# A change to a kernel

A Trainium2 kernel in Tile. Each change is traced through the code before it is run; then its result is given, and at the end why.

## The inputs

From the reference program:

~~~python
D_MODEL = 1024
BATCH = 1
SEQ = 256
DEPTH = 1
CHUNK = 64
Q_BLOCK = 128
SB_HEADS = 8
SB_HEAD_DIM = 64
SB_WIDTH = SB_HEADS * SB_HEAD_DIM
RW_HEADS = 8
RW_HEAD_DIM = 64
RW_WIDTH = RW_HEADS * RW_HEAD_DIM
W_LORA = 64
A_LORA = 64
G_LORA = 128
GN_EPS = RW_HEAD_DIM * 1e-5
N_BRANCH = 2
SB_COLS = 3 * SB_WIDTH
RW_COLS = 3 * RW_WIDTH + W_LORA + A_LORA + G_LORA
GATE_COLS = N_BRANCH * D_MODEL
IN_COLS = SB_COLS + RW_COLS + GATE_COLS
D_FF = ((8 * D_MODEL + 3 * 256 - 1) // (3 * 256)) * 256
RMS_EPS = 1e-6
MEM_LEN = 256
ATT_WIDTH = D_MODEL // 2
HEAD_DIM = 64
N_ATT_HEADS = ATT_WIDTH // HEAD_DIM
CONV_WIDTH = D_MODEL - ATT_WIDTH
CONV_K = 3
DILATED_PATTERNS = ((128, 1), (512, 4), (2048, 16))
N_MEM_HEADS = 4
MEM_HEAD_DIM = D_MODEL // N_MEM_HEADS
D_FF_2 = 4 * D_MODEL
NORM_EPS = 1e-6
NEG_INF = -1e30
IN_COLS_2 = 3 * ATT_WIDTH + 3 * CONV_WIDTH
_drawn_inputs = setup_inputs
def setup_inputs(seed=0):
    out = dict(first_inputs(seed))
    for name, value in second_inputs(seed + 1).items():
        if name != "x":
            out[name + "_2"] = value
    return out
def setup_inputs(seed=0):
    import zlib
    import numpy as np
    out = dict(_drawn_inputs(seed))
    spreads = {}
    factors = {'lnx_b': 4.558,
     'g_mix_2': 6.088,
     'g_attn_out_2': 8.0,
     'g_conv_out_2': 8.0,
     'g_xattn_2': 8.0,
     'g_mem_2': 8.0,
     'g_mlp_2': 7.439,
     'g_final_2': 2.725}
    for name, (base, spread) in spreads.items():
        noise = np.random.default_rng([zlib.crc32(name.encode()), seed]).standard_normal(out[name].shape)
        drawn = base * np.exp(spread * noise) if base else spread * noise
        out[name] = __import__('jax').numpy.asarray(drawn.astype(out[name].dtype))
    for name, factor in factors.items():
        out[name] = (out[name] * factor).astype(out[name].dtype)
    return out
~~~

## The kernel

This version passes the check below. Parts that the changes do not touch are left out, as marked.

~~~python
import math
from contextlib import ExitStack
import concourse.bass as bass
import concourse.tile as tile
from concourse import mybir
from concourse._compat import with_exitstack
F32 = mybir.dt.float32
F32R = mybir.dt.float32r
BF16 = mybir.dt.bfloat16
AF = mybir.ActivationFunctionType
ALU = mybir.AluOpType
AX = mybir.AxisListType
PSUM = bass.MemoryType.PSUM
DRAM = bass.MemoryType.DRAM
P = 128
T = 256
D = 1024
KC = D // P
# ... lines 19 to 24 stand in the diff
CH = 64
FF = 2816
NEG = -1e30
EPS = 1e-6
GN_EPS = HD * 1e-5
VECS = [
    ("norm_mix_pre", 8), ("b_gate", 16), ("mu_rw", 14), ("a0", 4), ("k_k", 4), ("k_a", 4),
    ("r_k", 4), ("lnx_w", 4), ("lnx_b", 4), ("norm_mix_post", 8), ("norm_ffn_pre", 8),
    ("norm_ffn_post", 8), ("g_mix_2", 8), ("conv_w_2", 12), ("g_attn_out_2", 4),
    ("g_conv_out_2", 4), ("g_xattn_2", 8), ("g_mem_2", 8), ("g_mlp_2", 8), ("g_final_2", 8),
]
VOFF = {}
_o = 0
for _n, _c in VECS:
    VOFF[_n] = _o
# ... lines 40 to 46 stand in the diff
COFF = {}
_o = 0
for _n, _c in CONSTS:
    COFF[_n] = (_o, _c)
    _o += _c
NCST = _o
NRES = COFF["eyeT"][0]
# ... lines 54 to 68 left out
class Net:
    def __init__(self, ctx, tc, io, dbg=None):
        self.tc, self.nc, self.io = tc, tc.nc, io
        self.dbg = dbg
        self.last_table = None
        self.queue, self.ready = [], []
        nc = self.nc
        pool = lambda name, bufs=1, **k: ctx.enter_context(tc.tile_pool(name=name, bufs=bufs, **k))
        self.keep = pool("keep")
# ... lines 78 to 89 stand in the diff
    def load_c(self, pool, name):
        o, w = COFF[name]
        t = pool.tile([P, w], F32, name=name)
        self.nc.scalar.dma_start(t, self.io["cst"][:, o:o + w])
        return t
    def v(self, name, i):
        o = VOFF[name] + i
        return self.vec[:, o:o + 1]
# ... lines 98 to 111 left out
    def plan(self, *items):
        for name, groups in items:
            per = -(-(WEIGHTS[name][0] // P) // KS)
            self.queue += [(name, g * per + b) for g in groups for b in range(per)]
    def fetch(self, ahead):
        while self.queue and len(self.ready) < ahead:
            name, i = self.queue.pop(0)
            self.ready.append((name, i, self.slab(name, i)))
    def slab(self, name, i):
# ... lines 121 to 123 left out
        raw = self.pr.tile([P, SW], F32, tag="wraw", name="wraw")
        hi = self.ph.tile([P, SW], F32R, tag="whi", name="whi")
        lo = self.pl.tile([P, SW], F32R, tag="wlo", name="wlo")
        nc.sync.dma_start(raw[:, :w], self.io[name][off:off + P * w].rearrange("(p n) -> p n", p=P))
# ... lines 128 to 132 left out
    def group(self, name, g, xh, xl, tok=False):
        per = -(-(WEIGHTS[name][0] // P) // KS)
        ps = self.pmm.tile([P, 2, T], F32, tag="mm", name="mm")
        for b in range(per):
            self.fetch(AHEAD)
            which, i, (hi, lo, k0, m) = self.ready.pop(0)
            assert (which, i) == (name, g * per + b), (which, i, name, g, b)
            for c in range(2):
                cc = slice(c * P, (c + 1) * P)
                for k in range(m):
                    for t, (w, a) in enumerate(((hi, xh), (hi, xl), (lo, xh))):
                        first = b == 0 and c == 0 and k == 0 and t == 0
                        last = b == per - 1 and c == 1 and k == m - 1 and t == 2
                        if tok:
                            lhsT, rhs = a[:, k0 + k, cc], w[:, k, :]
                        else:
                            lhsT, rhs = w[:, k, cc], a[:, k0 + k, :]
# ... lines 150 to 157 stand in the diff
        self.nc.scalar.copy(hi, src)
        self.nc.vector.tensor_sub(lo, src, hi.bitcast(F32))
    def rstd(self, pool, src, width, tag):
        acc = None
        for s in src:
# ... lines 163 to 180 stand in the diff
        return r
# ... lines 182 to 188 stand in the diff
        for s in src:
            acc = self.sumsq(pool, s, acc)
        self.nc.vector.tensor_add(acc[:, 0, :], acc[:, 0, :], acc[:, 1, :])
# ... lines 192 to 198 stand in the diff
            self.split(h, hi[:, 2 * i:2 * i + 2, :], lo[:, 2 * i:2 * i + 2, :])
def pairs(t):
    return [t[:, i:i + 2, :] for i in range(0, t.shape[1], 2)]
@with_exitstack
def network(ctx, tc, io, out, dbg=None):
    nc = tc.nc
    n = Net(ctx, tc, io, dbg)
    keep = n.keep
    nc.scalar.dma_start(n.vec, io["vec"])
    nc.scalar.dma_start(n.cst, io["cst"][:, :NRES])
    eps = keep.tile([P, 4], F32, name="eps")
    nc.vector.memset(eps[:, 0:1], EPS)
    nc.vector.memset(eps[:, 1:2], 1.0)
    nc.vector.memset(eps[:, 2:3], GN_EPS)
    nc.vector.memset(eps[:, 3:4], 10.0 * math.log(2.0))
# ... lines 214 to 220 stand in the diff
    for g in range(FF // 256):
        n.plan(("w_ffn_gate", [g]), ("w_ffn_up", [g]))
# ... lines 223 to 229 stand in the diff
    with ExitStack() as mid:
        mem = mid.enter_context(tc.tile_pool(name="mem", bufs=1, reuse_waits="tile"))
        kT = mem.tile([P, KC, T], F32, name="kT")
        vm = mem.tile([P, 2, D], F32, name="vm")
        kv = memory(n, mem, tmp, kT, vm)
        branch_add(n, tmp, mem, "w_o", n.xh, n.xl, "norm_mix_post")
        n.dump("x1", n.x.rearrange("p j c -> p (j c)"))
        kv(0, 1, 2)
        ffn(n, tmp)
        kv(3, 4, 5)
        hybrid(n, tmp)
# ... lines 241 to 251 stand in the diff
            return s4.tile([P, *(shape or (NP, T))], F32, tag="s4", name=name)
        def B(name, *shape):
            return b4.tile([P, *(shape or (NP, T))], F32, tag="b4", name=name)
        xin = [S("x0"), S("x1")]
        for i in range(4):
            nc.sync.dma_start(xin[i // 2][:, 2 * (i % 2):2 * (i % 2) + 2, :].rearrange("p c t -> p (c t)"),
                              n.io["x"][:, i * 512:(i + 1) * 512])
        nc.scalar.dma_start(n.vec, n.io["vec"])
        nc.scalar.dma_start(n.cst, n.io["cst"][:, :NRES])
        lg = S("lg", 2, 512)
        lora, gup = lg[:, 0, :], lg[:, 1, :]
        nc.scalar.dma_start(lora, n.io["lora"])
        nc.scalar.dma_start(gup, n.io["g_up"])
        wx = S("wx", 2, 512)
        w0b = wx[:, 0, :]
        nc.scalar.dma_start(w0b, n.io["w0"].rearrange("(o f) -> o f", o=1).to_broadcast([P, 512]))
        xs = wx[:, 1, :].rearrange("p (c t) -> p c t", c=2)
        n.table("natural_log_exp_and_others")
        xp = pairs(xin[0]) + pairs(xin[1])
        r = n.rstd(tmp, xp, D, "rs")
        n.normed(tmp, xp, r, "norm_mix_pre", n.xh, n.xl)
        omu = one.tile([P, 14], F32, name="omu")
        o = VOFF["mu_rw"]
        nc.vector.tensor_scalar(omu, n.vec[:, o:o + 14], -1.0, 1.0, op0=ALU.mult, op1=ALU.add)
        pad = [one.tile([P, 2, T + 1], F32, name=f"pad{i}") for i in range(2)]
        for t in pad:
# ... lines 278 to 286 left out
        shifted(0, xs, 0)
        kf = S("k")
        shifted(1, kf, 0)
        shifted(2, kf, 2)
        n.table("sigmoid_and_others")
        n.act(xs[0:64, 0, :], xs[0:64, 0, :], AF.Tanh)
        sg = S("sg", 2, 512)
# ... lines 294 to 300 stand in the diff
        for i in range(2):
            ps = n.ax("apre")
            for c in range(2):
                j = 2 * i + c
                n.mm(ps[:, c * T:(c + 1) * T], lora[64:128, j * P:(j + 1) * P], xs[64:128, 0, :],
                     start=c == 0)
                n.act(aT[:, j, :], ps[:, c * T:(c + 1) * T], AF.Sigmoid, bias=n.v("a0", j))
        n.act(xs[:, 1, :], xs[:, 1, :], AF.Sigmoid)
        gT = S("g")
        for i in range(2):
            ps = n.ax("gpre")
            for c in range(2):
                j = 2 * i + c
                n.mm(ps[:, c * T:(c + 1) * T], gup[:, j * P:(j + 1) * P], xs[:, 1, :], start=c == 0)
            nc.scalar.copy(gT[:, 2 * i:2 * i + 2, :], ps.rearrange("p (c t) -> p c t", c=2))
        n.table("natural_log_exp_and_others")
        lam = -math.exp(-0.5)
        EP = S("EP", 4 * NP, CH + 1)
        nc.vector.memset(EP[:, :, 0:1], 1.0)
        EN = S("EN")
        for i in range(2):
            ps = n.ax("cum")
            for c in range(2):
# ... lines 324 to 330 stand in the diff
                  scale=-lam)
        c16 = lambda t: t.rearrange("p j (c s) -> p (j c) s", s=CH)
        e5 = lambda e, h: e.rearrange("p (j h c) s -> p j h c s", h=2, c=2)[:, :, h]
        f5 = lambda t, h: t.rearrange("p j (h c s) -> p j h c s", h=2, s=CH)[:, :, h]
        Pex, Pin, Pend = EP[:, :, 0:CH], EP[:, :, 1:CH + 1], EP[:, :, CH:CH + 1]
        DP = one.tile([P, 2, NP, CH], F32, name="DP")
        for c in range(2):
            pe = EP.rearrange("p (j c) s -> p j c s", c=4)[:, :, 1 + c, CH:CH + 1]
            e64 = n.c("eye64").rearrange("p (o s) -> p o s", o=1).to_broadcast([P, NP, CH])
            nc.vector.tensor_mul(DP[:, c, :, :], e64, pe.to_broadcast([P, NP, CH]))
        kk = S("kk")
        for j in range(NP):
# ... lines 343 to 352 stand in the diff
            nc.vector.tensor_mul(kk[:, 2 * i:2 * i + 2, :], kk[:, 2 * i:2 * i + 2, :], cl)
        AR = [S(f"AR{h}", NP, 2, P) for h in range(2)]
        for h in range(2):
            nc.vector.tensor_mul(AR[h][:, :, 0, :].rearrange("p j (c s) -> p j c s", c=2),
                                 f5(kk, h), e5(Pex, h))
        nc.vector.tensor_mul(kk, kk, aT)
        nc.vector.tensor_mul(kk, kk, EN)
# ... lines 360 to 367 left out
        be, ke = S("be"), S("ke")
        pend = Pend.to_broadcast([P, 4 * NP, CH])
        nc.vector.tensor_mul(c16(be), c16(bt), pend)
        nc.vector.tensor_mul(c16(ke), c16(kap), pend)
        RX = [S(f"R{h}", NP, 2, P) for h in range(2)]
        BK = [S(f"BK{h}", NP, 2, P) for h in range(2)]
        for h in range(2):
            for q in range(2):
                ps = n.ax("tr")
                for i in range(2):
                    for k, src in enumerate((be, ke)):
                        nc.tensor.transpose(ps[:, (2 * i + k) * P:(2 * i + k + 1) * P],
                                            src[:, 2 * q + i, h * P:(h + 1) * P], n.c("ident"))
                nc.scalar.copy(BK[h][:, 2 * q:2 * q + 2, :, :],
                               ps.rearrange("p (i k s) -> p i k s", i=2, k=2))
            ps = n.ax("tr")
# ... lines 384 to 390 stand in the diff
            nc.vector.tensor_mul(AR[h][:, :, 1, :].rearrange("p j (c s) -> p j c s", c=2),
                                 f5(rT, h), e5(Pin, h))
        shifted(5, vT, 0)
        shifted(6, vT, 2)
        Vt = S("Vt", 2, NP, P)
        for h in range(2):
            ps = n.ax("tr")
            for j in range(NP):
                nc.tensor.transpose(ps[:, j * P:(j + 1) * P], vT[:, j, h * P:(h + 1) * P],
                                    n.c("ident"))
            nc.scalar.copy(Vt[:, h, :, :], ps.rearrange("p (j s) -> p j s", j=NP))
        bon = S("bon")
        for j in range(NP):
            nc.vector.scalar_tensor_tensor(bon[:, j, :], rT[:, j, :], n.v("r_k", j), k2[:, j, :],
                                           op0=ALU.mult, op1=ALU.mult)
        gb = S("gb")
        for i in range(2):
            ps = n.ax("bonus")
            n.mm(ps, n.c("blk"), bon[:, 2 * i:2 * i + 2, :])
            nc.vector.tensor_mul(gb[:, 2 * i:2 * i + 2, :], ps.rearrange("p (c t) -> p c t", c=2),
                                 vT[:, 2 * i:2 * i + 2, :])
        for j in range(NP):
            nc.vector.scalar_tensor_tensor(gb[:, j, :], gb[:, j, :], n.v("lnx_b", j), gT[:, j, :],
                                           op0=ALU.add, op1=ALU.mult)
            nc.scalar.activation(gT[:, j, :], gT[:, j, :], AF.Copy, scale=n.v("lnx_w", j))
        gw = gT
        M = [S(f"M{h}", NH, P) for h in range(2)]
        G = [S(f"G{h}", NH, P) for h in range(2)]
        Y0 = S("Y0")
        scrM = dr.tile([2, NH, 4, 32, 32], F32, name="scrM")
        for h in range(2):
            for j in range(NP):
                psn = n.ax("nv")
                for r_ in range(2):
                    rr = slice(64 * r_, 64 * r_ + 64)
                    ar = AR[h][rr, j, :, :].rearrange("p a s -> p (a s)")
                    ps = n.ax("mgnh")
                    n.mm(ps[:, :T], bt[rr, j, h * P:(h + 1) * P], ar)
# ... lines 429 to 435 stand in the diff
                    n.mm(psn[rr, P:2 * P], vs, nh[:, 1, :], start=False)
                nc.scalar.copy(RX[h][:, j, 1, :], psn[:, 0:P])
                nc.scalar.copy(Y0[:, j, h * P:(h + 1) * P], psn[:, P:2 * P])
        qs, ks, vs_ = B("qs"), B("ks"), B("vs", 2, 512)
        for g in range(2):
            ps = n.group("w_sb", g, n.xh, n.xl)
            nc.scalar.activation(qs[:, 2 * g:2 * g + 2, :], ps, AF.Copy, scale=HD ** -0.5)
# ... lines 443 to 451 left out
                nc.sync.dma_start(scrM[h, :, b, :, :].rearrange("u i t -> i u t"), M[h][bb, :, bb])
        Q = S("Q", 32, 32)
        qf = Q.rearrange("p i t -> p (i t)")
        for e in range(2):
            nc.sync.dma_start(qf[64 * e:64 * e + 64], scrM.rearrange("h u b i t -> (h u b) (i t)"))
        nc.vector.memset(qf[:, 0:1024:33], 1.0)
        Ti = one.tile([P, 16, 32], F32, name="Ti")
# ... lines 459 to 465 stand in the diff
        scrT = dr.tile([2, NH, 4, 32, 32], F32, name="scrT")
        sT = scrT.rearrange("h u b (e i) t -> e (h u b) (i t)", e=2)
        for e in range(2):
            nc.sync.dma_start(sT[e], Ti[64 * e:64 * e + 64].rearrange("p c t -> p (c t)"))
        TT = [S(f"TT{h}", NH, P) for h in range(2)]
        low = n.c("low32").rearrange("p (o c) -> p o c", o=1).to_broadcast([P, NH, P])
        for h in range(2):
            nc.gpsimd.memset(TT[h], 0.0)
            for b in range(4):
# ... lines 475 to 481 stand in the diff
        nc.scalar.copy(sbm, sbf)
        idb = one.tile([P, P], BF16, name="idb")
        nc.scalar.copy(idb, n.c("ident"))
# ... lines 485 to 511 stand in the diff
        Sd = [one.tile([P, NP, P], F32, name=f"Sd{c}") for c in range(3)]
        Ac = [one.tile([P, NP, P], F32, name=f"Ac{c}") for c in range(2)]
        for t in (*Sd, *Ac):
            nc.gpsimd.memset(t, 0.0)
        RH = S("RH")
        def solve(h):
            X = S(f"X{h}", NP, 2, P)
            for q in range(2):
                px = n.ax("px")
                for i in range(4):
                    u = 4 * q + i
# ... lines 523 to 534 stand in the diff
                src = px.rearrange("p (j r a s) -> p j r a s", j=2, r=2, a=2)
                for i in range(2):
                    for r_ in range(2):
                        (nc.scalar.copy if r_ else nc.vector.tensor_copy)(
                            X[:, 2 * q + i, :, 64 * r_:64 * r_ + 64], src[:, i, r_])
            pg = n.ax("pg")
            py = n.ax("pgu")
            for j in range(NP):
                for r_ in range(2):
                    rr = slice(64 * r_, 64 * r_ + 64)
                    g = G[h][:, 2 * j + r_, :]
                    n.mm(pg[rr, j * P:(j + 1) * P], X[:, j, 0, rr], g, start=j == 0)
                    n.mm(py[rr, j * P:(j + 1) * P], X[:, j, 1, rr], g, start=j == 0)
            hh = slice(h * P, (h + 1) * P)
            nc.vector.tensor_sub(RH[:, :, hh], AR[h][:, :, 1, :],
                                 pg.rearrange("p (j s) -> p j s", j=NP))
            nc.vector.tensor_add(Y0[:, :, hh], py.rearrange("p (j s) -> p j s", j=NP), Y0[:, :, hh])
            return X
        def state(c, X, prev):
            h, cc = c // 2, slice(CH * (c % 2), CH * (c % 2) + CH)
            if prev is not None:
                pa = n.ax("pa")
                for j in range(NP):
                    n.mm(pa[:, j * P:(j + 1) * P], X[cc, j, 0, :], BK[h][cc, j, 0, :], start=j == 0)
                for r_ in range(2):
# ... lines 560 to 563 left out
            pb = n.ax("pb")
            for j in range(NP):
                o = pb[:, j * P:(j + 1) * P]
                n.mm(o, BK[h][cc, j, 1, :], Vt[cc, h, j, :], start=j == 0)
                n.mm(o, BK[h][cc, j, 0, :], X[cc, j, 1, :], start=False)
            if prev is not None:
                for j in range(NP):
                    n.mm(pb[:, j * P:(j + 1) * P], Ac[c - 1][:, j, :], prev[:, j, :], start=False)
# ... lines 572 to 574 left out
                    Sd[c][rr, :, rr], pb[rr, :].rearrange("p (j s) -> p j s", j=NP)[:, :, rr])
            return Sd[c]
        def outputs(h):
            cs = [c for c in (2 * h, 2 * h + 1) if c > 0]
            ps = n.ax("ys")
            w = len(cs) * CH
            tt = slice(cs[0] * CH, (h + 1) * P)
            for j in range(NP):
                for i, c in enumerate(cs):
                    n.mm(ps[:, j * w + i * CH:j * w + (i + 1) * CH], Sd[c - 1][:, j, :],
                         RH[:, j, c * CH:(c + 1) * CH], start=j == 0 and i == 0)
            nc.vector.tensor_add(Y0[:, :, tt], ps[:, :NP * w].rearrange("p (j s) -> p j s", j=NP),
                                 Y0[:, :, tt])
        X0 = solve(0)
        s1 = state(0, X0, None)
        s2 = state(1, X0, s1)
        outputs(0)
        X1 = solve(1)
        state(2, X1, s2)
        outputs(1)
        n.dump("Y", Y0.rearrange("p j c -> p (j c)"))
# ... lines 596 to 604 left out
        gates(0)
        gates(1)
        n.table("sigmoid_and_others")
        sig(0)
        sig(1)
        for g in range(4):
            ps = n.group("w_sb_out", g, sh, sl)
            o = gr[g // 2][:, 2 * (g % 2):2 * (g % 2) + 2, :]
# ... lines 613 to 620 stand in the diff
            n.mm(ps, n.c("blk"), Y0[:, ii, :])
# ... lines 622 to 632 stand in the diff
            nc.vector.tensor_mul(yi, yi, gw[:, ii, :])
            nc.vector.tensor_add(yi, yi, gb[:, ii, :])
            n.split(yi, oh[:, ii, :], ol[:, ii, :])
        n.dump("o_rw", yc.rearrange("p j c -> p (j c)"))
        gates(2)
        gates(3)
        n.table("sigmoid_and_others")
        sig(2)
        sig(3)
        n.table("natural_log_exp_and_others")
# ... lines 643 to 649 stand in the diff
def branch_add(n, tmp, pool, w, hi, lo, gname):
    nc = n.nc
    f = pool.tile([P, KC, T], F32, tag="f", name="f")
    acc = None
    for g in range(4):
        ps = n.group(w, g, hi, lo)
        acc = n.sumsq(tmp, ps, acc)
        for c in range(2):
            nc.scalar.activation(f[:, 2 * g + c, :], ps[:, c, :], AF.Copy, scale=n.v(gname, 2 * g + c))
    r = n.rstd_of(tmp, acc, D, "rs").rearrange("p (o t) -> p o t", o=1).to_broadcast([P, 2, T])
# ... lines 660 to 666 left out
def ffn(n, tmp):
    nc, tc = n.nc, n.tc
    with tc.tile_pool(name="ffn", bufs=1, reuse_waits="tile") as pool:
        r = n.rstd(tmp, pairs(n.x), D, "rs")
        n.normed(tmp, pairs(n.x), r, "norm_ffn_pre", n.xh, n.xl)
        n.table("silu_and_others")
        fh = pool.tile([P, FF // P, T], F32R, name="fh")
# ... lines 674 to 683 stand in the diff
        branch_add(n, tmp, pool, "w_ffn_down", fh, fl, "norm_ffn_post")
    n.dump("x2", n.x.rearrange("p j c -> p (j c)"))
def memory(n, mem, tmp, kT, vm):
    nc = n.nc
    m = mem.tile([P, KC, T], F32, tag="f", name="mraw")
    nc.scalar.dma_start(m.rearrange("p c t -> p (c t)"), n.io["mem"])
    mh = mem.tile([P, KC, T], F32R, name="memh")
# ... lines 691 to 701 left out
def hybrid(n, tmp):
    nc, tc = n.nc, n.tc
    with ExitStack() as ctx:
        pool = ctx.enter_context(tc.tile_pool(name="hyb", bufs=1, reuse_waits="tile"))
# ... lines 706 to 719 left out
        at = pool.tile([P, NP, T], F32, name="at")
        dil = n.load_c(pool, "dil").rearrange("p (h s) -> p h s", h=2)
        for j in range(NP):
            po = n.ax("po")
            for r_ in range(2):
                rr = slice(64 * r_, 64 * r_ + 64)
                pz = n.ax("pz")
                n.mm(pz[:, 0:P], q[rr, j, 0:P], k[rr, j, 0:P])
                n.mm(pz[:, P:P + T], q[rr, j, P:T], k[rr, j, :], start=False)
                sc = tmp.tile([P, 384], F32, tag="t15", name="sc", bufs=5)
                st = tmp.tile([P, 8], F32, tag="st", name="st", bufs=4)
                w = tmp.tile([P, 384], F32, tag="t15", name="w", bufs=5)
                for h, cols in enumerate((slice(0, P), slice(P, P + T))):
                    nc.vector.tensor_tensor_reduce(
                        sc[:, cols], pz[:, cols], dil[:, h, :P * (h + 1)], 1.0, -NEG,
# ... lines 735 to 741 left out
                pt = n.ax("pt")
                nc.tensor.transpose(pt[:, 0:P], w[:, 0:P], n.c("ident"))
                nc.tensor.transpose(pt[:, P:T], w[:, P:T], n.c("ident"))
                nc.tensor.transpose(pt[:, T:T + P], w[:, T:T + P], n.c("ident"))
                wt = tmp.tile([P, 384], F32, tag="t15", name="wt2", bufs=5)
                nc.scalar.copy(wt, pt[:, :384])
                hc = slice((2 * j + r_) * 64, (2 * j + r_) * 64 + 64)
                n.mm(po[rr, 0:T], v[:, 0, hc], wt[:, 0:T])
                n.mm(po[rr, P:T], v[:, 1, hc], wt[:, T:384], start=False)
            nc.vector.tensor_copy(at[:, j, :], po[:, :T])
# ... lines 752 to 782 left out
def cross(n, tmp, kT, vm):
    nc, tc = n.nc, n.tc
    with ExitStack() as ctx:
        pool = ctx.enter_context(tc.tile_pool(name="xat", bufs=1, reuse_waits="tile"))
        acc = n.scaled(tmp, pairs(n.x), "g_xattn_2", n.xh, n.xl)
        pr = n.ax("rtok")
        for t in range(2):
            n.mm(pr[:, t:t + 1], acc[:, t * P:(t + 1) * P], n.ones[:, 0:1], start=t == 0)
        rt = pool.tile([P, 4], F32, name="rt")
        n.act(rt[:, 0:2], pr[:, 0:2], AF.Ln, bias=n.eps, scale=1.0 / D)
        n.act(rt[:, 0:2], rt[:, 0:2], AF.Exp, scale=-0.5)
        nc.vector.tensor_scalar(rt[:, 2:4], rt[:, 0:2], -1.0, None, op0=ALU.mult)
        oh = pool.tile([P, KC, T], F32R, name="xoh")
        ol = pool.tile([P, KC, T], F32R, name="xol")
        for h in range(4):
            q = pool.tile([P, 2, T], F32, tag="xq", name="xq", bufs=2)
            ps = n.group("w_q_mem_2", h, n.xh, n.xl)
            nc.scalar.activation(q, ps, AF.Copy, scale=-1.0 / 16.0)
            pz = n.ax("pz")
            for t in range(2):
                for c in range(2):
# ... lines 804 to 810 stand in the diff
            for t in range(2):
                n.act(w[:, t, :], pz[:, t * T:(t + 1) * T], AF.Exp, scale=rt[:, 2 + t:3 + t],
                      bias=st[:, t:t + 1],
                      accum_out=st[:, 2 + t:3 + t])
            nc.vector.reciprocal(st[:, 4:6], st[:, 2:4])
            for t in range(2):
                nc.vector.tensor_scalar(w[:, t, :], w[:, t, :], st[:, 4 + t:5 + t], None,
                                        op0=ALU.mult)
            pt = n.ax("pt")
            for s in range(2):
# ... lines 821 to 834 stand in the diff
    n.dump("x4", n.x.rearrange("p j c -> p (j c)"))
def mlp(n, tmp, out):
    nc, tc = n.nc, n.tc
    with ExitStack() as ctx:
        pool = ctx.enter_context(tc.tile_pool(name="mlp", bufs=1, reuse_waits="tile"))
# ... lines 840 to 846 stand in the diff
        ah = pool.tile([P, 32, T], F32R, name="ah")
# ... lines 848 to 856 stand in the diff
        y = pool.tile([P, KC, T], F32, name="y")
        acc = None
# ... lines 859 to 865 stand in the diff
            for c in range(2):
                nc.scalar.activation(y[:, 2 * g + c, :], t[:, c, :], AF.Copy,
                                     scale=n.v("g_final_2", 2 * g + c))
        r = n.rstd_of(tmp, acc, D, "rs").rearrange("p (o t) -> p o t", o=1).to_broadcast([P, 2, T])
        o = out.rearrange("(c p) t -> p c t", p=P)
        for i in range(0, KC, 2):
            nc.vector.tensor_mul(y[:, i:i + 2, :], y[:, i:i + 2, :], r)
            (nc.sync if i % 4 else nc.scalar).dma_start(o[:, i:i + 2, :], y[:, i:i + 2, :])
def constants():
    import numpy as np
    i = np.arange(P)
    f = np.float32
    c = {}
# ... lines 879 to 885 stand in the diff
    c["suffix"] = np.where(i[:, None] >= i[None, :], f(-1), f(0))
    c["negones"] = np.full((P, P), -1, f)
    tri = np.where(i[:, None] < i[None, :], f(0), f(NEG))
    c["sbmask"] = np.concatenate([tri, np.zeros((P, P), f), tri], 1)
    e = np.zeros((2, 16, 32), f)
    for a in range(2):
# ... lines 892 to 894 left out
    c["low32"] = (same & (i[:, None] // 32 != i[None, :] // 32)).astype(f)
# ... lines 896 to 898 left out
    n = ((t - s <= 128).astype(int) + ((t - s) % 4 == 0) + ((t - s) % 16 == 0)) * (s <= t)
    b = np.where(n > 0, -np.log(np.maximum(n, 1)), -NEG).astype(f)
    c["dil"] = b.reshape(2, P, T).transpose(1, 0, 2).reshape(P, 512)
    return np.ascontiguousarray(np.concatenate([c[k].reshape(P, w) for k, w in CONSTS], 1))
def arrays_of(inputs):
    import numpy as np
    g = {k: np.asarray(v) for k, v in inputs.items()}
# ... lines 906 to 914 left out
    a["vec"] = np.ascontiguousarray(np.concatenate([vecs[k].reshape(c, P).T for k, c in VECS], 1))
    a["cst"] = constants()
    a["lora"] = np.ascontiguousarray(np.concatenate([g["w_up"][0], g["a_up"][0]], 0))
    a["g_up"] = np.ascontiguousarray(g["g_up"][0])
    a["w0"] = np.ascontiguousarray(g["w0"][0])
# ... lines 920 to 933 left out
def kernel(**inputs):
# ... lines 935 to 938 left out
    arrays, io = {}, {}
    for name, a in arrays_of(inputs).items():
        arrays[f"in_{name}"] = a
        io[name] = nc.dram_tensor(f"in_{name}", a.shape, mybir.dt.from_np(a.dtype), kind="ExternalInput").ap()
    out = nc.dram_tensor("out_0", (D, T), F32, kind="ExternalOutput").ap()
    with tile.TileContext(nc) as tc:
        network(tc, io, out)
    r = run_bass_kernel_spmd(nc, [arrays], core_ids=[0])
    return np.ascontiguousarray(r.results[0]["out_0"].T).reshape(1, T, D)
~~~

## The check

Each version is built for the chip and then run in the instruction-level simulator with its race detector on. The run must end, and the outputs must be finite and agree with the reference within bounds. A version can fail by a data race, a semaphore race, a deadlock, NaN or inf, wrong values, a read of memory that it has not written, or a refusal by the build. The simulator fills memory that was never written with NaN and refuses most reads of bytes that still belong to an earlier tile. Tile gives a tile its slot at its first write; tiles of one tag take their slots in the order in which the code first writes them, while other ready work may be reordered; a deadlock over slots is found when the kernel is built.

## Change 1, to the kernel above

~~~diff
--- before.py
+++ after.py
@@ -19,6 +19,7 @@
 KS = 4
 SW = KS * 256
 AHEAD = 3
+T2 = 4
 HD = 64
 NH = 8
 NP = NH // 2
@@ -40,7 +41,7 @@
     _o += _c
 NVEC = _o
 CONSTS = [
-    ("ident", 128), ("blk", 128), ("tri", 128), ("wmask", 256),
+    ("ident", 128), ("blk", 128), ("wmask", 256),
     ("suffix", 128), ("negones", 128), ("low32", 128), ("eye64", 64),
     ("eyeT", 512), ("sbmask", 384), ("dil", 512),
 ]
@@ -78,12 +79,14 @@
         self.pr = pool("wraw", 3)
         self.ph = pool("whi", 4)
         self.pl = pool("wlo", 4)
-        self.pmm = pool("pmm", 3, space=PSUM)
-        self.pax = pool("pax", 5, space=PSUM)
         self.cst = self.keep.tile([P, NRES], F32, name="cst")
         self.vec = self.keep.tile([P, NVEC], F32, name="vec")
         self.xh = self.keep.tile([P, KC, T], F32R, name="xh")
         self.xl = self.keep.tile([P, KC, T], F32R, name="xl")
+    def psum(self, ctx, **bufs):
+        for k, b in bufs.items():
+            p = ctx.enter_context(self.tc.tile_pool(name=k, bufs=b, space=PSUM, reuse_waits="tile"))
+            setattr(self, "p" + k, p)
     def c(self, name):
         o, n = COFF[name]
         return self.cst[:, o:o + n]
@@ -150,8 +153,10 @@
                         self.nc.tensor.matmul(ps[:, c, :], lhsT, rhs, start=first, stop=last,
                                               skip_group_check=True)
         return ps
-    def ax(self, name="ax"):
+    def ax(self, name):
         return self.pax.tile([P, 512], F32, tag="ax", name=name)
+    def sx(self, name):
+        return self.psx.tile([P, 512], F32, tag="sx", name=name)
     def mm(self, out, lhsT, rhs, start=True, stop=True):
         self.nc.tensor.matmul(out, lhsT, rhs, start=start, stop=stop, skip_group_check=True)
     def split(self, src, hi, lo):
@@ -163,18 +168,18 @@
             acc = self.sumsq(pool, s, acc)
         return self.rstd_of(pool, acc, width, tag)
     def sumsq(self, pool, s, acc):
-        sq = pool.tile([P, 2, T], F32, tag="t2", name="sq", bufs=7)
+        sq = pool.tile([P, 2, T], F32, tag="t2", name="sq", bufs=T2)
         self.nc.scalar.activation(sq, s, AF.Square)
         if acc is None:
             return sq
-        a2 = pool.tile([P, 2, T], F32, tag="t2", name="sqa", bufs=7)
+        a2 = pool.tile([P, 2, T], F32, tag="t2", name="sqa", bufs=T2)
         self.nc.vector.tensor_add(a2, acc, sq)
         return a2
     def rstd_of(self, pool, acc, width, tag):
         ps = self.ax("ssum")
         self.nc.vector.tensor_add(acc[:, 0, :], acc[:, 0, :], acc[:, 1, :])
         self.mm(ps[:, :T], self.ones, acc[:, 0, :])
-        lg = pool.tile([P, T], F32, tag="t1", name="lg", bufs=6)
+        lg = pool.tile([P, T], F32, tag="t1", name="lg", bufs=1)
         r = pool.tile([P, T], F32, tag=tag, name=tag)
         self.act(lg, ps[:, :T], AF.Ln, bias=self.eps, scale=1.0 / width)
         self.act(r, lg, AF.Exp, scale=-0.5)
@@ -182,7 +187,7 @@
     def scaled(self, pool, src, gname, hi, lo):
         acc = None
         for i, s in enumerate(src):
-            h = pool.tile([P, 2, T], F32, tag="t2", name="nh", bufs=7)
+            h = pool.tile([P, 2, T], F32, tag="t2", name="nh", bufs=T2)
             for j in range(2):
                 self.nc.scalar.activation(h[:, j, :], s[:, j, :], AF.Copy, scale=self.v(gname, 2 * i + j))
             self.split(h, hi[:, 2 * i:2 * i + 2, :], lo[:, 2 * i:2 * i + 2, :])
@@ -192,7 +197,7 @@
         return acc[:, 0, :]
     def normed(self, pool, src, r, gname, hi, lo):
         for i, s in enumerate(src):
-            h = pool.tile([P, 2, T], F32, tag="t2", name="nh", bufs=7)
+            h = pool.tile([P, 2, T], F32, tag="t2", name="nh", bufs=T2)
             for j in range(2):
                 self.nc.vector.scalar_tensor_tensor(
                     h[:, j, :], s[:, j, :], self.v(gname, 2 * i + j), r, op0=ALU.mult, op1=ALU.mult)
@@ -214,7 +219,6 @@
     n.ones = keep.tile([P, P], F32, name="ones")
     nc.vector.memset(n.ones, 1.0)
     n.eps, n.one, n.gneps, n.kkb = (eps[:, i:i + 1] for i in range(4))
-    tmp = ctx.enter_context(tc.tile_pool(name="tmp", bufs=1))
     n.plan(("w_rw", range(7)), ("w_sb", range(6)), ("w_gate", range(4)), ("w_sb_out", range(4)),
            ("w_gate", range(4, 8)), ("w_rw_out", range(4)), ("w_o", range(4)),
            ("w_kv_mem_2", range(3)))
@@ -223,7 +227,9 @@
     n.plan(("w_ffn_down", range(4)), ("w_kv_mem_2", range(3, 6)), ("w_in_2", range(12)),
            ("w_out_2", range(4)), ("w_kv_mem_2", range(6, 8)), ("w_q_mem_2", range(4)),
            ("w_o_mem_2", range(4)), ("w_up_2", range(16)), ("w_down_2", range(4)))
-    first(n, tmp)
+    first(n)
+    tmp = ctx.enter_context(tc.tile_pool(name="tmp", bufs=1, reuse_waits="tile"))
+    n.psum(ctx, mm=4, ax=4)
     res = ctx.enter_context(tc.tile_pool(name="res", bufs=1, reuse_waits="tile"))
     n.x = res.tile([P, KC, T], F32, name="x")
     nc.scalar.dma_start(n.x.rearrange("p c t -> p (c t)"), io["x"])
@@ -241,11 +247,13 @@
         kv(6, 7)
         cross(n, tmp, kT, vm)
     mlp(n, tmp, out)
-def first(n, tmp):
+def first(n):
     nc, tc = n.nc, n.tc
     with ExitStack() as ctx:
+        tmp = ctx.enter_context(tc.tile_pool(name="tmp1", bufs=1))
+        n.psum(ctx, mm=2, ax=3, sx=3)
         one = ctx.enter_context(tc.tile_pool(name="one", bufs=1))
-        s4 = ctx.enter_context(tc.tile_pool(name="s4", bufs=16))
+        s4 = ctx.enter_context(tc.tile_pool(name="s4", bufs=15))
         b4 = ctx.enter_context(tc.tile_pool(name="b4", bufs=7))
         dr = ctx.enter_context(tc.tile_pool(name="dr", bufs=1, space=DRAM))
         def S(name, *shape):
@@ -294,7 +302,7 @@
         for h in range(2):
             ps = n.ax("wraw")
             n.mm(ps, xs[0:64, 0, h * P:(h + 1) * P], lora[0:64, :])
-            wr = tmp.tile([P, 512], F32, tag="t2", name="wr", bufs=7)
+            wr = tmp.tile([P, 512], F32, tag="c2", name="wr", bufs=3)
             nc.vector.tensor_add(wr, ps, w0b)
             n.act(sg[:, h, :], wr, AF.Sigmoid)
         aT = S("a")
@@ -324,7 +332,7 @@
                 for h in range(2):
                     j = 2 * i + c
                     n.mm(ps[:, c * T + h * P:c * T + (h + 1) * P], sg[:, h, j * P:(j + 1) * P],
-                         n.c("tri"), start=c == 0 and h == 0)
+                         n.c("wmask")[:, P:], start=c == 0 and h == 0)
             n.act(EP[:, 8 * i:8 * i + 8, 1:], ps.rearrange("p (c t) -> p c t", t=CH), AF.Exp,
                   scale=lam)
             n.act(EN[:, 2 * i:2 * i + 2, :], ps.rearrange("p (c t) -> p c t", c=2), AF.Exp,
@@ -343,10 +351,10 @@
             nc.scalar.activation(kk[:, j, :], kf[:, j, :], AF.Copy, scale=n.v("k_k", j))
         for i in range(2):
             ps = n.ax("kss")
-            ksq = tmp.tile([P, 2, T], F32, tag="t2", name="ksq", bufs=7)
+            ksq = tmp.tile([P, 2, T], F32, tag="c2", name="ksq", bufs=3)
             nc.scalar.activation(ksq, kk[:, 2 * i:2 * i + 2, :], AF.Square)
             n.mm(ps, n.c("blk"), ksq)
-            cl = tmp.tile([P, 2, T], F32, tag="t2", name="cl", bufs=7)
+            cl = tmp.tile([P, 2, T], F32, tag="c2", name="cl", bufs=3)
             nc.vector.tensor_scalar(cl, ps.rearrange("p (c t) -> p c t", c=2), 1e-24, None, op0=ALU.max)
             n.act(cl, cl, AF.Ln, scale=float(2 ** 20))
             n.act(cl, cl, AF.Exp, scale=-0.5, bias=n.kkb)
@@ -384,7 +392,7 @@
             for j in range(NP):
                 nc.tensor.transpose(ps[:, j * P:(j + 1) * P], AR[h][:, j, 0, :], n.c("ident"))
             nc.scalar.copy(RX[h][:, :, 0, :], ps.rearrange("p (j s) -> p j s", j=NP))
-        rT, vT = S("r"), S("v")
+        rT, vT = (s4.tile([P, NP, T], F32, tag="rv", name=k, bufs=2) for k in "rv")
         shifted(3, rT, 0)
         shifted(4, rT, 2)
         for h in range(2):
@@ -429,7 +437,7 @@
                     n.mm(ps[:, T:], kap[rr, j, h * P:(h + 1) * P], ar, start=False)
                     nc.vector.tensor_mul(M[h][:, 2 * j + r_, :], ps[:, :P], n.c("wmask")[:, :P])
                     nc.vector.tensor_mul(G[h][:, 2 * j + r_, :], ps[:, P:T], n.c("wmask")[:, P:])
-                    nh = tmp.tile([P, 2, P], F32, tag="t1", name="nhm", bufs=6)
+                    nh = tmp.tile([P, 2, P], F32, tag="c1", name="nhm", bufs=3)
                     nc.vector.tensor_mul(nh.rearrange("p a s -> p (a s)"), ps[:, T:], n.c("wmask"))
                     vs = Vt[:, h, j, rr]
                     n.mm(psn[:, rr], nh[:, 0, :], vs, start=r_ == 0)
@@ -459,7 +467,7 @@
         o, w = COFF["eyeT"]
         nc.scalar.dma_start(Ti.rearrange("p c t -> p (c t)"), n.io["cst"][:, o:o + w])
         for t in range(1, 32):
-            pr = tmp.tile([P, 16, 32], F32, tag="t2", name="pr", bufs=7)
+            pr = tmp.tile([P, 16, 32], F32, tag="c2", name="pr", bufs=3)
             q = Q[:, 0:t + 1, t:t + 1].rearrange("p i o -> p o i").to_broadcast([P, 16, t + 1])
             nc.vector.tensor_mul(pr[:, :, :t + 1], Ti[:, :, :t + 1], q)
             nc.vector.tensor_reduce(Ti[:, :, t:t + 1], pr[:, :, :t + 1], axis=AX.X, op=ALU.add)
@@ -475,7 +483,7 @@
                 bb = slice(32 * b, 32 * b + 32)
                 nc.sync.dma_start(TT[h][bb, :, bb], scrT[h, :, b, :, :].rearrange("u i t -> i u t"))
             nc.vector.tensor_mul(M[h], M[h], low)
-        sbf = tmp.tile([P, 384], F32, tag="t15", name="sbf", bufs=5)
+        sbf = tmp.tile([P, 384], F32, tag="t15", name="sbf", bufs=4)
         o, w = COFF["sbmask"]
         nc.scalar.dma_start(sbf, n.io["cst"][:, o:o + w])
         sbm = one.tile([P, 384], BF16, name="sbm")
@@ -485,27 +493,27 @@
         sh = b4.tile([P, NP, T], F32R, tag="b4", name="sh")
         sl = b4.tile([P, NP, T], F32R, tag="b4", name="sl")
         for j in range(NP):
-            po = n.ax("po")
+            po = n.sx("po")
             for r_ in range(2):
                 rr = slice(64 * r_, 64 * r_ + 64)
-                pz = n.ax("pz")
+                pz = n.sx("pz")
                 n.mm(pz[:, 0:T], ks[rr, j, 0:P], qs[rr, j, :])
                 n.mm(pz[:, T:T + P], ks[rr, j, P:T], qs[rr, j, P:T], start=False)
                 n.mm(pz[:, :384], idb, sbm, start=False)
-                zm = tmp.tile([P, 384], F32, tag="t15", name="zm", bufs=5)
-                ab = tmp.tile([P, 384], F32, tag="t15", name="ab", bufs=5)
+                zm = tmp.tile([P, 384], F32, tag="t15", name="zm", bufs=4)
+                ab = tmp.tile([P, 384], F32, tag="t15", name="ab", bufs=4)
                 nc.scalar.activation(ab, pz[:, :384], AF.Abs)
                 n.act(ab, ab, AF.Exp, scale=-1.0)
                 n.act(ab, ab, AF.Ln, bias=n.one)
                 nc.vector.scalar_tensor_tensor(zm, pz[:, :384], 0.0, ab, op0=ALU.max, op1=ALU.add)
                 n.mm(pz[:, :384], n.c("suffix"), zm, start=False)
                 n.mm(pz[:, P:T], n.c("negones"), zm[:, T:384], start=False)
-                wt = tmp.tile([P, 384], F32, tag="t15", name="wt", bufs=5)
+                wt = ab
                 n.act(wt, pz[:, :384], AF.Exp)
                 hc = slice((2 * j + r_) * 64, (2 * j + r_) * 64 + 64)
                 n.mm(po[rr, 0:T], vs_[:, 0, hc], wt[:, 0:T])
                 n.mm(po[rr, P:T], vs_[:, 1, hc], wt[:, T:384], start=False)
-            of = tmp.tile([P, T], F32, tag="t1", name="of", bufs=6)
+            of = tmp.tile([P, T], F32, tag="sb1", name="of", bufs=1)
             nc.vector.tensor_copy(of, po[:, :T])
             n.dump(f"o_sb{j}", of)
             n.split(of, sh[:, j, :], sl[:, j, :])
@@ -523,12 +531,12 @@
                     n.mm(px[:, i * P:(i + 1) * P].rearrange("p (a s) -> p a s", a=2),
                          TT[h][:, u, :], RX[h][:, u // 2, :, 64 * (u % 2):64 * (u % 2) + 64],
                          start=i == 0)
-                x0 = tmp.tile([P, 4, P], F32, tag="t2", name="x0", bufs=7)
+                x0 = tmp.tile([P, 4, P], F32, tag="c2", name="x0", bufs=3)
                 nc.scalar.copy(x0.rearrange("p i s -> p (i s)"), px)
                 py = n.ax("py")
                 for i in range(4):
                     n.mm(py[:, i * P:(i + 1) * P], M[h][:, 4 * q + i, :], x0[:, i, :], start=i == 0)
-                y1 = tmp.tile([P, 4, P], F32, tag="t2", name="y1", bufs=7)
+                y1 = tmp.tile([P, 4, P], F32, tag="c2", name="y1", bufs=3)
                 nc.scalar.copy(y1.rearrange("p i s -> p (i s)"), py)
                 for i in range(4):
                     n.mm(px[:, i * P:(i + 1) * P], TT[h][:, 4 * q + i, :], y1[:, i, :], start=False)
@@ -613,8 +621,8 @@
             nc.vector.tensor_mul(o, ps, o)
         n.table("natural_log_exp_and_others")
         yc = S("yc")
-        oh = s4.tile([P, NP, T], F32R, tag="s4", name="oh")
-        ol = s4.tile([P, NP, T], F32R, tag="s4", name="ol")
+        oh = s4.tile([P, NP, T], F32R, tag="rv", name="oh", bufs=2)
+        ol = s4.tile([P, NP, T], F32R, tag="rv", name="ol", bufs=2)
         for i in range(2):
             ii = slice(2 * i, 2 * i + 2)
             ps = n.ax("mean")
@@ -622,11 +630,11 @@
             yi = yc[:, ii, :]
             nc.vector.scalar_tensor_tensor(yi, ps.rearrange("p (c t) -> p c t", c=2), -1.0 / HD,
                                            Y0[:, ii, :], op0=ALU.mult, op1=ALU.add)
-            sq = tmp.tile([P, 2, T], F32, tag="t2", name="ysq", bufs=7)
+            sq = tmp.tile([P, 2, T], F32, tag="c2", name="ysq", bufs=3)
             nc.scalar.activation(sq, yi, AF.Square)
             pv = n.ax("var")
             n.mm(pv, n.c("blk"), sq)
-            lv = tmp.tile([P, 2, T], F32, tag="t2", name="lgv", bufs=7)
+            lv = tmp.tile([P, 2, T], F32, tag="c2", name="lgv", bufs=3)
             n.act(lv, pv.rearrange("p (c t) -> p c t", c=2), AF.Ln, bias=n.gneps, scale=1.0 / HD)
             n.act(lv, lv, AF.Exp, scale=-0.5)
             nc.vector.tensor_mul(yi, yi, lv)
@@ -643,7 +651,7 @@
         for g in range(4):
             ps = n.group("w_rw_out", g, oh, ol)
             gg = slice(2 * (g % 2), 2 * (g % 2) + 2)
-            t = tmp.tile([P, 2, T], F32, tag="t2", name="mt", bufs=7)
+            t = tmp.tile([P, 2, T], F32, tag="t2", name="mt", bufs=T2)
             nc.vector.tensor_mul(t, ps, gr[2 + g // 2][:, gg, :])
             nc.vector.tensor_add(t, t, gr[g // 2][:, gg, :])
             n.split(t, n.xh[:, 2 * g:2 * g + 2, :], n.xl[:, 2 * g:2 * g + 2, :])
@@ -674,10 +682,10 @@
         fl = pool.tile([P, FF // P, T], F32R, name="fl")
         for g in range(FF // 256):
             pg = n.group("w_ffn_gate", g, n.xh, n.xl)
-            s = tmp.tile([P, 2, T], F32, tag="t2", name="s", bufs=7)
+            s = tmp.tile([P, 2, T], F32, tag="t2", name="s", bufs=T2)
             n.act(s, pg, AF.Silu)
             pu = n.group("w_ffn_up", g, n.xh, n.xl)
-            m = tmp.tile([P, 2, T], F32, tag="t2", name="m", bufs=7)
+            m = tmp.tile([P, 2, T], F32, tag="t2", name="m", bufs=T2)
             nc.vector.tensor_mul(m, pu, s)
             n.split(m, fh[:, 2 * g:2 * g + 2, :], fl[:, 2 * g:2 * g + 2, :])
         n.table("natural_log_exp_and_others")
@@ -804,7 +812,7 @@
                     n.mm(pz[:, t * T:(t + 1) * T], q[:, c, t * P:(t + 1) * P], kT[:, 2 * h + c, :],
                          start=t == 0 and c == 0)
             st = tmp.tile([P, 8], F32, tag="st", name="st", bufs=4)
-            w = tmp.tile([P, 2, T], F32, tag="t2", name="w", bufs=7)
+            w = tmp.tile([P, 2, T], F32, tag="t2", name="w", bufs=T2)
             nc.vector.tensor_reduce(st[:, 0:2], pz.rearrange("p (t s) -> p t s", t=2), axis=AX.X,
                                     op=ALU.min)
             nc.vector.tensor_mul(st[:, 0:2], st[:, 0:2], rt[:, 0:2])
@@ -821,14 +829,14 @@
                 for t in range(2):
                     nc.tensor.transpose(pt[:, s * T + t * P:s * T + (t + 1) * P],
                                         w[:, t, s * P:(s + 1) * P], n.c("ident"))
-            wt = tmp.tile([P, 2, T], F32, tag="t2", name="wt", bufs=7)
+            wt = tmp.tile([P, 2, T], F32, tag="t2", name="wt", bufs=T2)
             nc.scalar.copy(wt.rearrange("p s t -> p (s t)"), pt)
             po = n.ax("po")
             for c in range(2):
                 for s in range(2):
                     n.mm(po[:, c * T:(c + 1) * T], vm[:, s, h * 256 + c * P:h * 256 + (c + 1) * P],
                          wt[:, s, :], start=c == 0 and s == 0)
-            of = tmp.tile([P, 2, T], F32, tag="t2", name="of", bufs=7)
+            of = tmp.tile([P, 2, T], F32, tag="t2", name="of", bufs=T2)
             nc.vector.tensor_copy(of.rearrange("p c t -> p (c t)"), po)
             n.split(of, oh[:, 2 * h:2 * h + 2, :], ol[:, 2 * h:2 * h + 2, :])
         plain_add(n, tmp, "w_o_mem_2", oh, ol)
@@ -840,7 +848,7 @@
         acc = n.scaled(tmp, pairs(n.x), "g_mlp_2", n.xh, n.xl)
         ps = n.ax("ssum")
         n.mm(ps[:, :T], n.ones, acc)
-        lg = tmp.tile([P, T], F32, tag="t1", name="lg", bufs=6)
+        lg = tmp.tile([P, T], F32, tag="t1", name="lg", bufs=1)
         r2 = pool.tile([P, T], F32, name="r2")
         n.act(lg, ps[:, :T], AF.Ln, bias=n.eps, scale=1.0 / D)
         n.act(r2, lg, AF.Exp, scale=-1.0)
@@ -848,9 +856,9 @@
         al = pool.tile([P, 32, T], F32R, name="al")
         for g in range(16):
             ps = n.group("w_up_2", g, n.xh, n.xl)
-            a = tmp.tile([P, 2, T], F32, tag="t2", name="a", bufs=7)
+            a = tmp.tile([P, 2, T], F32, tag="t2", name="a", bufs=T2)
             nc.scalar.activation(a, ps, AF.Relu)
-            m = tmp.tile([P, 2, T], F32, tag="t2", name="m", bufs=7)
+            m = tmp.tile([P, 2, T], F32, tag="t2", name="m", bufs=T2)
             nc.vector.scalar_tensor_tensor(m, ps, 0.0, a, op0=ALU.max, op1=ALU.mult)
             n.split(m, ah[:, 2 * g:2 * g + 2, :], al[:, 2 * g:2 * g + 2, :])
         r2 = r2.rearrange("p (o t) -> p o t", o=1).to_broadcast([P, 2, T])
@@ -859,7 +867,7 @@
         for g in range(4):
             gg = slice(2 * g, 2 * g + 2)
             ps = n.group("w_down_2", g, ah, al)
-            t = tmp.tile([P, 2, T], F32, tag="t2", name="dn", bufs=7)
+            t = tmp.tile([P, 2, T], F32, tag="t2", name="dn", bufs=T2)
             nc.vector.tensor_mul(t, ps, r2)
             nc.vector.tensor_add(t, t, n.x[:, gg, :])
             acc = n.sumsq(tmp, t, acc)
@@ -879,7 +887,6 @@
     c["ident"] = np.eye(P, dtype=f)
     same = i[:, None] // 64 == i[None, :] // 64
     c["blk"] = same.astype(f)
-    c["tri"] = (same & (i[:, None] <= i[None, :])).astype(f)
     strict = same & (i[:, None] < i[None, :])
     incl = same & (i[:, None] <= i[None, :])
     c["wmask"] = np.concatenate([np.where(strict, f(-1), f(0)), incl.astype(f)], 1)
~~~

### Trace

1. Hunks in order.
 - `T2 = 4`; constant `tri` dropped, so `NRES` falls by 128 columns.
 - The fixed PSUM pools (mm 3, ax 5) become `psum()`: mm 2, ax 3, sx 3 in `first`; mm 4, ax 4 afterwards.
 - `sx()` is added.
 - Tag `t2` goes from 7 to 4 slots and `t1` from 6 to 1.
 - `tmp` splits into `tmp1` (inside `first`) and a later `tmp`.
 - `s4` goes from 16 to 15 slots; `r`, `v`, `oh`, `ol` move to tag `rv`, 2 slots.
 - `wr`, `ksq`, `cl`, `pr`, `x0`, `y1`, `ysq`, `lgv` move to `c2` (3); `nhm` to `c1` (3); `of` to `sb1` (1).
 - The `tri` operand becomes `wmask[:, P:]`.
 - `t15` in `first` goes from 5 to 4, and `wt = ab`.

2. Constant. `tri` was `same & (i <= j)`. The second half of `wmask` is `incl`, the same expression, 128 columns. `NRES` is now 128+128+256+128+128+128+64 = 960, and the load and the tile both use `NRES`. The values are equal.

3. PSUM banks. Each tile is [P,512] or [P,2,256] fp32, 2 KiB, one bank. `first` holds 2+3+3 = 8 and the rest 4+4 = 8, which matches the eight banks the Trainium skill gives per partition. `first` closes its pools before `n.psum(ctx, mm=4, ax=4)`. `n.group` inside `first` finds `pmm` set by the earlier call.

4. `sx` order. `po` is first written after `pz` of r_=0, so the order is pz, po, pz, then the next j. Each `pz` ends with `n.act(wt, pz...)`, so three slots move on.

5. `wt = ab`. `ab` is read by the `zm` instruction, and then `wt` is written from `pz` after the suffix matmuls, which read `zm`. These are accesses of one tile, so the later write carries a dependency on the earlier read. Live at once in an iteration are `ab` and `zm`, with four slots.

6. `t2` with 4 slots. The worst printed loop is in `mlp`: `t`, `sq`, old `acc`, new `a2`, which is four. First writes run t0, sq0, t1, sq1, a1, t2, sq2, a2. a1 can take the slot of t0, whose last reads are the `y` activations of g=0; t2 can take that of sq0, read last by a1. It progresses. `lg` with one slot is read at once by the Exp.

7. SBUF in `first`, bytes per partition, rounded to 32.
 - keep: 3840+608+8192+8192+32+512 = 21376.
 - Weights: 12288+16384+16384 = 45056.
 - `tmp1`: t2 8192, c2 6144, t1 1024, c1 3072, t15 6144, sb1 1024, rs 1024 = 26624.
 - `one`, printed tiles: omu 64, pads 4160, DP 2048, Ti 2048, sbm 768, idb 256, Sd 6144, Ac 4096 = 19584.
 - `s4`: `EP` is 16*65*4 = 4160, so 15*4160 = 62400, plus rv 8192.
 - `b4`: 7*4096 = 28672.
 - The sum is 211904, against about 212992. The printed tiles fit by about 1 KiB; unprinted tiles may add to this.

8. `s4` slots. Does any moment need more than 15? Count the tiles live in the `M`/`G` loop.
 - `gT` (read at the end as `gw`): 1.
 - `AR0`, `AR1` (read there and in `solve`): 3.
 - `bt` and `kap`, read by `n.mm(ps[:, :T], bt[rr, j, ...])` and `n.mm(ps[:, T:], kap...)` for both h: 5. Their definitions are left out. The printed lines make `kk` into kk*a*EN, which fits `bt`; `kap` is a same-size tile whose pool is not shown.
 - `R0`, `R1` (row 0 read in `solve`): 7.
 - `BK0`, `BK1` (read in `state`): 9.
 - `Vt`: 10.
 - `gb`: 11.
 - `M0`, `G0`, `Y0` from h=0: 14.
 - `M1` and `G1` at h=1: 16.
 `r` and `v` are not in this count. They were already dead by then in the old version, so moving them to `rv` frees nothing here, while the pool lost one slot. Sixteen slots held exactly this set before.

9. Can anything be given back while `G1` waits? At h=1, j=0, r_=0, `M1` takes slot 15 and `G[1]` has none. That `ps` (ax slot 1) is held until `G1` is written from it. `nh` reads the same bank of `ps` after the `G1` multiply, and Tile keeps these two reads in code order, so `nh` and with it `psn` wait too; `ps` for r_=1 comes after `psn` in the tag's order. So no `ax` tile of a later j is written. `bt` and `kap` are read last at j=3, out of reach. `M0` is read in `solve(0)`, as are `R0` and `G0`; `solve` takes ax slots later in the tag's order and needs `TT0`, which comes after `Q` in the `s4` order, after `G1`. `AR`, `BK`, `Vt`, `gb`, `gT` and `Y0` all have later reads. Nothing is returned.

10. Does a later point also exceed 15? With `bt` and `kap` gone, 14 remain; `Q` makes 15; after `Q` dies, `TT0` makes 15 and `TT1` 16. There the first matmuls of `px` for q=0 and q=1 finish with `R0` without needing `X0`, using `px`, `py`, `px` in three ax slots, so `R0` can return its slot. That point can move, unlike step 9.

11. Remaining tags. `c2` with 3 slots: `x0`, `y1` and `ksq`, `cl` are used in pairs, each released by the next instructions. `rv`: `oh` reuses the slot of `r`, read last by `bon` and the `AR` products, and `ol` that of `v`, read last by `gb`. Both readers precede in code.

12. Weighing. The SBUF sum is tight but the printed part fits. Data ordering follows tile dependencies. The strongest finding is the sixteenth `s4` tile, `G1`, with 15 slots, blocking on every schedule if `bt` and `kap` both sit in `s4`; only the unprinted pool of these two could close it. The forecast is a slot deadlock found when the kernel is built.

Verdict before the run: it deadlocks (chance of passing: 30 in 100).

### Result

The version deadlocked.

~~~text
DeadlockException: Deadlock detected!
Tile G1_813 (needed by I-905, InstTensorTensor from kernel.py::439) is waiting for a slot of tag 's4' of pool 's4' (bufs=15); all of that tag's slots are held by AR0_453, AR1_454, BK0_471, BK1_472, EN_412, G0_812, M0_810, M1_811, R0_469, R1_470, Vt_777, Y0_814, g_400, gb_795, kk_430.
Tile whi_2598 (needed by I-2601, InstTensorCopy from kernel.py::131) is waiting for a slot of tag 'whi' (without tag= or offset=, a tile's tag is its name) of pool 'whi' (bufs=4); all of that tag's slots are held by whi_2454, whi_2484, whi_2526, whi_2562.
Tile wraw_2772 (needed by I-2775, InstDMACopy from kernel.py::130) is waiting for a slot of tag 'wraw' (without tag= or offset=, a tile's tag is its name) of pool 'wraw' (bufs=3); all of that tag's slots are held by wraw_2597, wraw_2633, wraw_2742.
If the tiles on a line above must be live at the same time, raise bufs= for their tag or give some of them another tag.
  line 951, in kernel: with tile.TileContext(nc) as tc:
~~~

## Trying a fix

Steps 8 and 9 found this fault. The message's `s4` line lists their fifteen holders, with `kk_430` and `EN_412` apparently serving as the `bt` and `kap` whose definitions are left out, while `G1_813` waits as the sixteenth. The `whi` and `wraw` lines are likely prefetch backed up behind it.

~~~diff
--- before.py
+++ after.py
@@ -424,5 +424,5 @@
         gw = gT
         M = [S(f"M{h}", NH, P) for h in range(2)]
-        G = [S(f"G{h}", NH, P) for h in range(2)]
+        G = [S("G0", NH, P), s4.tile([P, NH, P], F32, tag="rv", name="G1", bufs=2)]
         Y0 = S("Y0")
         scrM = dr.tile([2, NH, 4, 32, 32], F32, name="scrM")
~~~

`r` and `v` are last read by `bon`, `Vt` and `gb`, so `G1` finds a free `rv` slot of its own size, 4096 bytes, at no extra space. `oh` takes the other slot, and `ol` follows `solve(1)`. With `TT1`, `s4` stands at 15; `X0` then needs `R0` returned through `px`, `py`, `px` on three `ax` slots. That tight passage and the unprinted tiles are the remaining risks. Chance of passing: 82 in 100.

The patched version passed the check.

The run confirms that moving `G1` to tag `rv` cures the fault for the check; the patched version was not run on a chip. It shows neither which slot `oh` took nor how `X0` got one. The attempt says "apparently" of `bt` and `kap`, whose definitions are left out, and "likely" of the `whi` and `wraw` lines. `s4` stays at 15 and nothing of the change is given up, though `G1` now waits for `r` or `v` to be released.

## Why change 1 failed

The rule, from the message and the stated slot order, is that tiles of one tag that must be live at once need that many slots. Sixteen were live before the change too, and `bufs=16` fitted exactly. The line that lowers it to 15 is the fault. Moving `r` and `v` to `rv` saved nothing at this point, since both were already dead, but it left `rv` idle there.

On a chip. The build stops while the instructions are being ordered, so no program exists and nothing reaches a chip.

The trace in hindsight. Step 8 decided it with its count ending at `G1`, and step 9 held in its finding that no holder is released. The holders `EN_412` and `kk_430` fill the two places in `s4` that steps 8 and 12 kept open for `bt` and `kap`. That they are these two is inferred, since the lines that define `bt` and `kap` are left out.

The message does not show step 9's order of `ax` tiles, but it names no waiting `ax` tile, which agrees with that step. Step 7's sum recounts to 211904 bytes, and the message reports no shortage of space. Step 10's count stops before `X0` and was not run with `G1` in `s4`. The patched version, with one `s4` tile fewer there, gets past that point.

To carry over. When a change lowers `bufs` of a shared tag, list the tiles that must be live at the fullest point, including early ones read only at the end. Count moved tiles as a saving only if they were live there.
